# A change to a kernel

A Trainium2 kernel in Tile. Each change is traced through the code before it is run; then its result is given, and at the end why.

## The inputs

From the reference program:

~~~python
D_MODEL = 1024
BATCH = 1
SEQ = 1024
DEPTH = 1
DEC_BATCH = 1
DEC_SEQ = 64
PAST_LEN = 512
CHUNK = 64
Q_BLOCK = 128
NORM_EPS = 1e-6
SSM_D_INNER = 2 * D_MODEL
SSM_HEAD_DIM = 64
SSM_HEADS = SSM_D_INNER // SSM_HEAD_DIM
SSM_GROUPS = 4
SSM_HEADS_PER_GROUP = SSM_HEADS // SSM_GROUPS
SSM_D_STATE = 128
SSM_CONV = 4
SSM_CONV_DIM = SSM_D_INNER + 2 * SSM_GROUPS * SSM_D_STATE
DT_MIN = 1e-3
DT_MAX = 1e-1
ATT_HEADS = 8
ATT_HEAD_DIM = 64
ATT_QK_WIDTH = 2 * ATT_HEADS * ATT_HEAD_DIM
ATT_V_WIDTH = ATT_HEADS * 2 * ATT_HEAD_DIM
ROPE_THETA = 500000.0
ROT_DIM = ATT_HEAD_DIM // 4
D_FF = 2816
FFN_CONV = 3
IN_SIZES = (SSM_D_INNER, SSM_CONV_DIM, SSM_HEADS, ATT_QK_WIDTH, ATT_QK_WIDTH, ATT_V_WIDTH, D_MODEL, D_MODEL)
IN_WIDTH = sum(IN_SIZES)
kernel_name = "hybrid_ssd_diffattn_convffn_stream_step"
~~~

The reference program's inputs, by name, type and shape:

~~~text
x_prompt: float32 [1, 1024, 1024]
x_sample: float32 [1, 64, 1024]
cache_k: float32 [1, 1, 512, 16, 64]
cache_v: float32 [1, 1, 512, 8, 128]
state_ssm: float32 [1, 1, 32, 64, 128]
state_ssm_conv: float32 [1, 1, 3, 3072]
state_ffn_conv: float32 [1, 1, 2, 2816]
norm_mix_w: float32 [1, 1024]
w_in: float32 [1, 1024, 10272]
ssm_conv_w: float32 [1, 4, 3072]
ssm_conv_b: float32 [1, 3072]
ssm_dt_bias: float32 [1, 32]
ssm_a_log: float32 [1, 32]
ssm_d: float32 [1, 32]
ssm_norm_w: float32 [1, 2048]
q_norm_w: float32 [1, 64]
k_norm_w: float32 [1, 64]
lambda_q1: float32 [1, 64]
lambda_k1: float32 [1, 64]
lambda_q2: float32 [1, 64]
lambda_k2: float32 [1, 64]
subln_w: float32 [1, 128]
w_branch_ssm: float32 [1, 2048, 1024]
w_branch_attn: float32 [1, 1024, 1024]
w_out: float32 [1, 1024, 1024]
norm_ffn_w: float32 [1, 1024]
w_up: float32 [1, 1024, 5632]
ffn_conv_w: float32 [1, 3, 2816]
ffn_conv_b: float32 [1, 2816]
w_down: float32 [1, 2816, 1024]
~~~

## The kernel

This version passes the check below. Parts that the changes do not touch are left out, as marked.

~~~python
# ... lines 1 to 6 stand in the diff
from concourse._compat import with_exitstack
F32 = mybir.dt.float32
R32 = mybir.dt.float32r
AF = mybir.ActivationFunctionType
ALU = mybir.AluOpType
AX = mybir.AxisListType
PSUM = bass.MemoryType.PSUM
DRAM = bass.MemoryType.DRAM
P = 128
D = 1024
KT = D // P
TP, TS = 1024, 64
T = TP + TS
PAST = 512
WIDE = ((0, 384), (384, 384), (768, 320))
# ... lines 22 to 25 left out
FT = DFF // P
NORM = (128, 256, 192, 192, 192, 128)
LN_EXP = "natural_log_exp_and_others"
DOWN = (8, 6, 8)
QW = T // 4
ROWS = dict(fa=8, fb=8, fu=4, fs=2, fp=3, fh=2)
PARTS = ("b11", "t2", "b21", "t3", "t1", "t4", "b22")
FPADW = 2 + TP + 2 + TS
# ... lines 34 to 40 stand in the diff
QR = 10
QSQ = 1
NXR = 4
NSQ = 3
QUICK = 400
AT = 4
AHEAD_IN = 100
AHEAD = 100
# ... lines 49 to 64 stand in the diff
N_PRM = 836
@with_exitstack
def hybrid_layer(ctx: ExitStack, tc: tile.TileContext, xT, prm, cst, rope, wvd, win, wbs, wba, wout, wup, wdn,
                 ckT, cv, st0, yT, kT, v, ssm, conv, ffn):
    nc = tc.nc
    V, S, G, PE = nc.vector, nc.scalar, nc.gpsimd, nc.tensor
    act = S.activation
    load = nc.sync.dma_start
    dram = ctx.enter_context(tc.tile_pool(name="dram", bufs=1, space=DRAM))
    cp = ctx.enter_context(tc.tile_pool(name="cp", bufs=1))
# ... lines 75 to 80 stand in the diff
    x_sc = scratch("x_sc", [3 * D, T])
    o_sc, y_sc = scratch("o_sc", [2 * D, T]), scratch("y_sc", [2 * D, T])
    z_sc, g_sc = scratch("z_sc", [2 * D, T]), scratch("g_sc", [2 * D, T])
    a_sc = scratch("a_sc", [32, T])
    x1_sc, x2_sc, x3_sc = (scratch(n, [D, T]) for n in ("x1_sc", "x2_sc", "x3_sc"))
    h_sc = scratch("h_sc", [DFF, T])
    par = cp.tile([P, N_PRM], F32, name="par")
    con = cp.tile([P, 4 * P], F32, name="con")
    ident, ones, tri, blk = (con[:, i * P : (i + 1) * P] for i in range(4))
    eps_t = cp.tile([P, 1], F32, name="eps_t")
    V.memset(eps_t, EPS)
    def col(o):
        return par[:, o : o + 1]
    pm = ctx.enter_context(tc.tile_pool(name="pm", bufs=2, space=PSUM))
    more, at_bank = (None, 0), 0
    def acc(w):
        nonlocal at_bank
        pool, n = more
        at_bank = (at_bank + 1) % (n + 2)
        pool, tag = (pool, "mx") if at_bank < n else (pm, "mm")
        t = pool.tile([P, 512], F32, name=tag, tag=tag)
        return t[:, :w]
    wp = tc.alloc_tile_pool(name="wp", bufs=1, side="right")
    xn_pool = tc.alloc_tile_pool(name="xn", bufs=1, side="right")
    xn = [xn_pool.tile([P, KT, T], R32, name=f"xn_{u}") for u in ("hi", "lo")]
    bx = None
    def rows_by_part(name):
        return [[bx.tile([P, KT, w], R32, name=f"{name}_{u}{x}", tag=f"{u}{x}") for u in ("hi", "lo")]
                for x, (c, w) in enumerate(WIDE)]
    extra, turn, ahead, quick = None, 0, AHEAD_IN, QUICK
    def weights(block, k, m, pool=None):
        nonlocal turn
# ... lines 113 to 121 stand in the diff
            S.copy(hi, w)
            V.tensor_tensor(out=lo, in0=w, in1=hi, op=ALU.subtract)
        return hi, lo
    def product(ps, terms):
        n = len(terms)
        for i, (a_hi, a_lo, b_hi, b_lo) in enumerate(terms):
            PE.matmul(ps, a_hi, b_hi, start=i == 0, stop=False)
            PE.matmul(ps, a_hi, b_lo, start=False, stop=False)
            PE.matmul(ps, a_lo, b_hi, start=False, stop=i == n - 1)
    def project(block, evac):
        w_hi, w_lo = weights(block, KT, P)
        for c, w in WIDE:
            ps = acc(w)
            product(ps, [(w_hi[:, k], w_lo[:, k], *(t[:, k, c : c + w] for t in xn)) for k in range(KT)])
            with tc.high_priority(quick or ahead):
                evac(ps, c, w)
            yield
    def branch(stage, side, src, wts, gates, adds, out):
        parts = rows_by_part("b")
        for (c, w), (hi, lo) in zip(WIDE, parts):
# ... lines 142 to 150 left out
        for ms in TURNS:
            wt = [weights(wts[m], KT, P) for m in ms]
            for (c, w), (hi, lo) in zip(WIDE, parts):
                for m, (w_hi, w_lo) in zip(ms, wt):
# ... lines 155 to 159 left out
                    to = beside[0] if beside else side()[:, :w]
# ... lines 161 to 176 left out
    def run(gen):
        for _ in gen:
            pass
    def rstd_of(pool, out, mean, w, tag, scale=1.0, top=384, t=None):
        t = t or [pool.tile([P, top], F32, name=f"{tag}{i}", tag=f"{tag}{i}") for i in range(2)]
        u, r = (x[: out.shape[0], :w] for x in t)
        act(u, mean, AF.Ln, bias=eps_t[: out.shape[0]], scale=scale)
        act(r, u, AF.Exp, scale=-0.5)
        act(u, r, AF.Square, scale=math.sqrt(0.5 * scale))
# ... lines 186 to 194 stand in the diff
    more = s1.enter_context(tc.tile_pool(name="psx", bufs=3, space=PSUM)), 3
# ... lines 196 to 204 stand in the diff
        for x, w in enumerate(NORM):
            xc = nx.tile([P, KT, max(NORM)], F32, name="xc", tag="xc", bufs=3)
            ps = stat(w)
            for k in range(KT):
                load(out=xc[:, k, :w], in_=xT[:, k, c : c + w])
                if x == 0 and k == 3:
# ... lines 211 to 215 left out
            for k in range(KT):
                sq = nx.tile([P, max(NORM)], F32, name="nsq", tag="nsq", bufs=NSQ)
# ... lines 218 to 222 left out
            rs = nx.tile([P, max(NORM)], F32, name="nrs", tag="nrs", bufs=2)
# ... lines 224 to 231 left out
    def staged(name):
        return st.tile([P, 384], F32, name=name, tag="zr", bufs=ZR)
    def values(f, dt=None, pools=(None, None), out=staged):
        m = 256 if dt is None else 272
        w2 = [weights(win[B_V + 2 * f - 4 + u] if dt is None else wvd[2 * f + u], 4, m, pools[u]) for u in range(2)]
        for i in range(9):
            n = min(P, T - i * P)
            ps = acc(m)[:n]
            hi, lo = (t[:, :, P * i : P * i + n] for t in xn)
            product(ps, [(hi[:, k], lo[:, k],
                          w2[k // 4][0][:, k % 4], w2[k // 4][1][:, k % 4]) for k in range(KT)])
            vo = out("vo")[:, :256]
            with tc.high_priority(quick or ahead):
                S.copy(vo[:n], ps[:, :256])
                if dt is not None:
                    V.tensor_tensor(out=dt[:n, i, 16 * f : 16 * f + 16], in0=ps[:, 256:],
                                    in1=par[:n, O_DTB + 16 * f : O_DTB + 16 * f + 16], op=ALU.add)
# ... lines 249 to 318 stand in the diff
            u = dtw
            act(e, u, AF.Abs)
            act(e, e, AF.Exp, scale=-1.0)
            V.tensor_scalar_add(t, e, 2.0)
            V.reciprocal(t, t)
            V.tensor_tensor(out=t, in0=t, in1=e, op=ALU.mult)
            V.tensor_tensor(out=t2, in0=t, in1=t, op=ALU.mult)
# ... lines 326 to 336 left out
            pa = stat(288)
            PE.matmul(pa, tri, flat(da), start=True, stop=True)
            V.tensor_scalar(flat(nacum), pa, -1.0, None, ALU.mult)
            pl = stat(288)
            PE.matmul(pl, ones, flat(da), start=True, stop=True)
            act(flat(decs), pl, AF.Exp)
# ... lines 343 to 349 stand in the diff
                    n = min(P, T - i * P)
                    PE.matmul(pf[:32, i * P - c : i * P - c + n], da[:n, i], tri[:n, :n], start=True, stop=True)
# ... lines 352 to 366 stand in the diff
        return [t[:, half(kh), QW * q : QW * (q + 1)] for t in xn]
    def split(hi, lo, src):
        S.copy(hi, src)
# ... lines 370 to 387 stand in the diff
        yield own(s2)
        yield own(q12)
        G.tensor_tensor(out=q21, in0=q11, in1=q21, op=ALU.subtract)
        yield own(q21)
        t = [wp.tile([P, WMAX], R32, name=n, tag=n, bufs=2) for n in ("w_hi", "w_lo")]
        for i, src in enumerate((s1, q22)):
            hi, lo = (x[:, 512 * i : 512 * i + 512] for x in t)
            split(hi, lo, src)
            yield hi, lo
        G.tensor_tensor(out=s2, in0=q12, in1=s2, op=ALU.subtract)
# ... lines 398 to 450 stand in the diff
            self.t = {}
            self.u1, self.u2 = (couple(mrow("fu", n)) for n in ("u1", "u2"))
        def at(self, r, h):
            if (r, h) not in self.t:
# ... lines 455 to 460 stand in the diff
        def take(self, r, h, s, ps, u):
            t = self.at(r, h)[:, QW * s : QW * (s + 1)]
            if u is None:
                act(t, ps, AF.Silu)
            else:
                V.tensor_tensor(out=t, in0=ps, in1=u[:, s], op=ALU.add)
            if s == 1:
                t = self.at(r, h)[:, : 2 * QW]
                if u is not None:
                    act(t, t, AF.Silu)
                load(out=z_sc[P * self.f[r] : P * (self.f[r] + 1), 2 * QW * h : 2 * QW * (h + 1)], in_=t)
    class Conv(Rows):
        def made(self, r, h):
            t = self.t[r, h]
            if h == 0:
                G.memset(t[:, 0:3], 0.0)
            else:
                o = O_CS + 3 * self.f[r]
                G.tensor_copy(t[:, 483:486], par[:, o : o + 3])
        def take(self, r, h, s, ps, u):
            t = self.at(r, h)
            for o, d, n in ((0, 3 + QW * s, QW),) if (h, s) != (1, 1) else ((0, 3 + QW, 208), (208, 486, 64)):
                if u is None:
                    S.copy(t[:, d : d + n], ps[:, o : o + n])
                else:
                    V.tensor_tensor(out=t[:, d : d + n], in0=ps[:, o : o + n], in1=u[:, s, o : o + n], op=ALU.add)
            if s == 1:
                if h == 0:
                    G.tensor_copy(self.at(r, 1)[:, 0:3], t[:, 544:547])
                    self.convolve(r, 0)
                    if r == 1:
                        self.convolve(r, 1)
                elif r == 0:
                    self.convolve(r, 1)
        def convolve(self, r, h):
            f, t, n = self.f[r], self.at(r, h), 544 + 3 * h
            if h == 1:
                G.tensor_copy(conv_o[:, f, 0:3], t[:, 480:483])
                G.tensor_copy(conv_o[:, f, 3:6], t[:, 547:550])
            cc = mrow("cc", "cc")[:, :n]
            cw = lambda i: col(O_CW + 4 * f + i)
            act(cc, t[:, :n], AF.Identity, bias=col(O_CB + f), scale=cw(0))
            for i in range(1, 4):
                V.scalar_tensor_tensor(cc, t[:, i : i + n], cw(i), cc, ALU.mult, ALU.add)
# ... lines 505 to 512 stand in the diff
            if start:
                banks[key, s] = acc(QW)
            ps, w, b = banks[key, s], left[p], X[PARTS[p], s]
            for k in range(4):
                c = slice(P * k, P * (k + 1))
                for i, (x, y) in enumerate(((0, 0), (0, 1), (1, 0))):
                    PE.matmul(ps, w[x][:, c], b[y][:, k], start=start and k == i == 0, stop=k == 3 and i == 2,
                              skip_group_check=not start)
            return ps
        at = yield
        for _ in range(14):
            p, s = at
            if p == 0:
                S.copy(u1[:, s], pile("a", p, s, True))
            elif p == 1:
                V.tensor_tensor(out=u2[:, s], in0=pile("b", p, s, True), in1=u1[:, s], op=ALU.add)
            elif p == 2:
                to.take(0, 0, s, pile("a", p, s, False), None)
            elif p == 3:
                V.tensor_tensor(out=u1[:, s], in0=pile("b", p, s, False), in1=u1[:, s], op=ALU.add)
            elif p == 4:
                to.take(1, 1, s, pile("c", p, s, True), u1)
            elif p == 5:
                to.take(1, 0, s, pile("d", p, s, True), u1)
            else:
# ... lines 538 to 565 stand in the diff
        for j in tiles:
            def evac(ps, c, w):
                gt = staged("gt")[:, :w]
                act(gt, ps, AF.Tanh, scale=0.5)
# ... lines 570 to 580 stand in the diff
          tc.tile_pool(name="psc", bufs=1, space=PSUM) as psc, tc.tile_pool(name="psa", bufs=1, space=PSUM) as pa):
        def head_tiles(h):
            def fetch(name, n, b, parts):
                t = ak.tile([P, n], R32, name=name, tag=name, bufs=b)
                for lo, src in parts:
                    load(out=t[lo : lo + src.shape[0]].bitcast(F32), in_=src)
                return t
            by_head = lambda d: [d.rearrange("(x h) t -> h x t", h=16)[2 * h + c] for c in range(2)]
            q, k, ck = by_head(q_st), by_head(k_st), by_head(c_st)
# ... lines 590 to 600 left out
        def attend(h, i, tiles, o_t, ssq, s0):
# ... lines 602 to 606 left out
            both = None
            sc = []
            for c in range(2):
                if nk <= 512:
                    if both is None:
                        both = psc.tile([P, 1024], F32, name="sc", tag="sc", bufs=2)
# ... lines 613 to 616 left out
                for a in range(0, nk, 512):
                    b = min(512, nk - a)
                    if i < 8:
                        r_hi, r_lo = kh_t[c][:, a : a + b], kl_t[c][:, a : a + b]
                    elif a == 0:
                        r_hi, r_lo = ch_t[c], cl_t[c]
                    else:
# ... lines 624 to 630 stand in the diff
                    V.tensor_reduce(out=mx[:n, c : c + 1], in_=ps[:n, :nk], axis=AX.X, op=ALU.max, negate=True)
            if both is not None:
                b3 = both.rearrange("p (c k) -> p c k", c=2)
                V.memset(b3[0:64, :, nk - 64 : nk], NEG)
                V.tensor_reduce(out=mx[:n], in_=b3[:n, :, :nk], axis=AX.X, op=ALU.max, negate=True)
            pr = []
            for c in range(2):
                p_t = at.tile([P, 1024], F32, name="p_t", tag="p_t", bufs=4)
                dst = s0[:n, i : i + 1] if c == 0 else sm[:n, 0:1]
                act(p_t[:n, :nk], sc[c][:n, :nk], AF.Exp, bias=mx[:n, c : c + 1], accum_out=dst)
                pr.append(p_t)
# ... lines 642 to 648 stand in the diff
                pt = pa.tile([P, 512], F32, name="pt", tag="pt", bufs=2)
                a4 = at.tile([P, 512], F32, name="a_t", tag="a_t", bufs=AT)
                a_t.append(a4)
                full = 0
                for b in range(b0, min(nb, b0 + 4)):
                    kw = min(P, nk - b * P)
                    PE.transpose(pt[:kw, (b - b0) * P : (b - b0) * P + n], pr[1][:n, b * P : b * P + kw], ident[:n, :n])
# ... lines 656 to 677 left out
        def head_out(h, o_t, ssq, s0):
            ms, rs, t0, t1 = (at.tile([P, 9], F32, name=n, tag=n, bufs=2) for n in ("ms", "ors", "on0", "on1"))
# ... lines 680 to 688 left out
            for b0 in range(0, 9, 4):
                pt = pa.tile([P, 512], F32, name="pt2", tag="pt", bufs=2)
                top = min(9, b0 + 4)
# ... lines 692 to 701 left out
        tiles = head_tiles(0)
# ... lines 703 to 712 left out
        V.tensor_tensor(out=nlam, in0=lam[:, 1:2], in1=lam[:, 0:1], op=ALU.subtract)
        V.tensor_scalar_add(nlam, nlam, -LAMBDA_INIT)
        late = []
        for h in range(8):
            if h:
                tiles = head_tiles(h)
            o_t = at.tile([P, 9, P], F32, name="o_t", tag="o_t", bufs=2)
            ssq = at.tile([P, 9], F32, name="ssq", tag="ssq", bufs=2)
            s0 = at.tile([P, 9], F32, name="s0", tag="s0", bufs=2)
            V.memset(ssq, 1.0)
            V.memset(s0, 1.0)
# ... lines 724 to 743 stand in the diff
            four = slice(4 * P * g, 4 * P * (g + 1))
            for u in range(2):
                load(out=t[:, u, :w], in_=x_sc[P * (16 + 4 * u + g) : P * (17 + 4 * u + g), c : c + w])
            for d, src in ((t[:, 2:, :w], x_sc), (z, z_sc)):
                load(out=d, in_=src[four, c : c + w].rearrange("(j p) t -> p j t", p=P))
            return t[:, 0:2], t[:, 2:6], z
        def front(g, ch, o, bx, xs):
            L = P if ch < 8 else TS
            c0, cs = P * ch, slice(o, o + L)
            h8 = slice(8 * g, 8 * g + 8)
# ... lines 754 to 760 left out
            for j in range(4):
                PE.transpose(tr[:L, P * j : P * (j + 1)], xs[:, j, cs], ident)
            cb = psi.tile([P, 512], F32, name="cb", tag="cb")
            PE.transpose(cb[:L, 0:P], bx[:, 0, cs], ident)
            PE.matmul(cb[:L, P : P + L], bx[:, 0, cs], bx[:, 1, cs], start=True, stop=True)
            b_cb = sp.tile([P, 2 * P], F32, name="b_cb", tag="b_cb", bufs=3)
            S.copy(b_cb[:L, : P + L], cb[:L, : P + L])
# ... lines 768 to 774 stand in the diff
            V.tensor_tensor(out=bc[:L, :, :L], in0=bc[:L, :, :L], in1=b_cb[:L, P : P + L].unsqueeze(1).to_broadcast([L, 8, L]), op=ALU.mult)
            return L, cs, bc, e2, b_cb, xdt, xw
        def back(g, ch, bx, y, state, start, L, cs, bc, e2, b_cb, xdt, xw):
            h8 = slice(8 * g, 8 * g + 8)
            yi = psi.tile([P, 4, P], F32, name="yi", tag="yi")
# ... lines 780 to 811 left out
        def normed(g, c, w, xs, zt, y):
            rows = slice(4 * P * g, 4 * P * (g + 1))
            part = lambda d: d[rows, c : c + w].rearrange("(j p) t -> p j t", p=P)
            ps = psi.tile([P, 512], F32, name="gst", tag="cb")[:, :w]
            PE.matmul(ps, ones, zt[:, 0], start=True, stop=True)
            rs = sp.tile([P, 384], F32, name="grs", tag="grs", bufs=2)[:, :w]
# ... lines 818 to 825 left out
        def scan():
# ... lines 827 to 829 left out
            def begin(i, g, c, w, o):
                return front(g, (c + o) // P, o, *got[i][:2])
            coming = begin(*steps[0])
            for n, (i, g, c, w, o) in enumerate(steps):
                now, coming = coming, begin(*steps[n + 1]) if n + 1 < len(steps) else None
# ... lines 835 to 859 left out
        def side():
            return bs.tile([P, 384], F32, name="b_g", tag="b_r", bufs=BR)
        def branch_tiles():
# ... lines 863 to 866 left out
            bs = tc.alloc_tile_pool(name="bs", bufs=1, side="right")
# ... lines 868 to 871 left out
        bs, filler = None, chain(filler, branch_tiles())
        for i in scan():
            fill(SCAN_STEPS)
        load(out=conv, in_=conv_o)
# ... lines 876 to 879 left out
    def unit(pool, tag):
# ... lines 881 to 893 left out
    rows = tc.alloc_tile_pool(name="rw", bufs=1)
# ... lines 895 to 900 left out
    def row(tag, name, dt=F32):
        return rows.tile([P, 2 * QW + 4 * (tag in ("fb", "fp"))], dt, name=name, tag=tag, bufs=ROWS[tag])
    def couple(t):
        return t[:, : 2 * QW].rearrange("p (a t) -> p a t", a=2)
    def split(hi, lo, src):
        S.copy(hi, src)
        V.tensor_tensor(out=lo, in0=src, in1=hi, op=ALU.subtract)
    x1 = [[] for _ in range(4)]
# ... lines 909 to 911 left out
    def output(m, quarters):
        if quarters[0] != 3:
            kept[m] = weights(wout[m], KT, P)
        w_hi, w_lo = kept[m]
        for q in quarters:
            cs = slice(QW * q, QW * (q + 1))
# ... lines 918 to 929 left out
            else:
                sq = row("fh", "sq")[:, :QW]
                act(sq, x, AF.Square)
                G.tensor_tensor(out=sums[q], in0=sums[q], in1=sq, op=ALU.add)
    def norm(q):
        ps = psf.tile([P, 512], F32, name="st2", tag="st2")[:, :QW]
        PE.matmul(ps, ones, sums[q], start=True, stop=True)
        t = [row("fu", "n2") for _ in range(2)]
        rs = t[1][:, :QW]
# ... lines 939 to 943 left out
    def part(name, s, src):
        hi, lo = B[name, s] = [unit(*at) for at in home[name, s]]
        for j in range(2):
            js = slice(2 * j, 2 * j + 2)
            split(hi[:, js], lo[:, js], src[j])
    def differences(s, eng):
        b11, b21, b12, b22 = x1[s][:2], x1[s][2:], x1[2 + s][:2], x1[2 + s][2:]
        t2 = [couple(row("fs", "t2")) for _ in range(2)]
        for j in range(2):
            eng.tensor_tensor(out=b11[j], in0=b12[j], in1=b11[j], op=ALU.subtract)
        for j in range(2):
            V.tensor_tensor(out=t2[j], in0=b22[j], in1=b11[j], op=ALU.subtract)
        part("t2", s, t2)
        for j in range(2):
            G.tensor_tensor(out=b12[j], in0=b22[j], in1=b12[j], op=ALU.subtract)
        part("t1", s, b11)
        part("t3", s, b12)
        for j in range(2):
            V.tensor_tensor(out=b21[j], in0=b21[j], in1=t2[j], op=ALU.subtract)
        part("t4", s, b21)
        part("b22", s, b22)
    def left_parts(f):
        a = []
        for r in range(2):
            w = wp.tile([P, WMAX], F32, name="w_f", tag="w_f", bufs=2)
# ... lines 969 to 971 left out
        s1, s2 = (row("fs", n)[:, :512] for n in ("ws1", "ws2"))
        G.tensor_tensor(out=s1, in0=q21, in1=q22, op=ALU.add)
        G.tensor_tensor(out=s2, in0=s1, in1=q11, op=ALU.subtract)
# ... lines 975 to 981 left out
        G.tensor_tensor(out=q21, in0=q11, in1=q21, op=ALU.subtract)
        yield own(q21)
        t = [wp.tile([P, WMAX], R32, name=n, tag=n, bufs=2) for n in ("w_hi", "w_lo")]
        for i, src in enumerate((s1, q22)):
# ... lines 986 to 988 left out
        G.tensor_tensor(out=s2, in0=q12, in1=s2, op=ALU.subtract)
        hi, lo = (wp.tile([P, WMAX], R32, name=n, tag=n, bufs=2)[:, :512] for n in ("w_hi", "w_lo"))
# ... lines 991 to 1007 left out
    left = {0: list(left_parts(0))}
    coming = left_parts(1)
# ... lines 1010 to 1016 left out
        hi, lo = (unit(*at) for at in home[name, s])
# ... lines 1018 to 1052 left out
        at = yield
        for _ in range(14):
# ... lines 1055 to 1092 left out
    early = [(p, s) for p in (0, 2) for s in range(2)]
    rest = [[(p, s) for s in range(2) for p in (1, 3, 4, 5, 6)], [(p, s) for p in (1, 3, 4, 5, 6) for s in range(2)]]
    for at in early:
# ... lines 1096 to 1098 left out
    for _ in range(2):
        more_left(1)
    for at in early:
        pairs[1].send(at)
    for i, at in enumerate(rest[0]):
# ... lines 1104 to 1108 left out
        coming = left_parts(f + 1) if f + 1 < FT else iter(())
# ... lines 1110 to 1119 left out
    load(out=ffn, in_=ffn_o)
# ... lines 1121 to 1157 left out
    win = np.concatenate([blocks(by_dim(q)), blocks(by_dim(k)), vb, blocks(z), blocks(xbc), blocks(gs), blocks(ga)])
# ... lines 1159 to 1184 left out
    rope = np.stack([tab(np.cos), tab(np.sin)], 1)
# ... lines 1186 to 1199 left out
    yT, kT, v, ssm, conv, ffn = got
# ... lines 1201 to 1204 left out
    st = ssm.reshape(2, P, 32, 64).transpose(0, 2, 3, 1)
# ... lines 1206 to 1210 left out
def kernel(**inputs):
# ... lines 1212 to 1218 left out
    for name, a in pack(inputs).items():
        arrays[f"in_{name}_dram"] = a
        args.append(nc.dram_tensor(f"in_{name}_dram", a.shape, _mybir.dt.from_np(a.dtype), kind="ExternalInput").ap())
    for i, (shape, dtype) in enumerate(_OUTS):
        dt = _mybir.dt.from_np(_np.dtype(dtype))
        args.append(nc.dram_tensor(f"out_{i}_dram", shape, dt, kind="ExternalOutput").ap())
# ... lines 1225 to 1228 left out
~~~

## The check

Each version is built for the chip and then run in the instruction-level simulator with its race detector on. The run must end, and the outputs must be finite and agree with the reference within bounds. A version can fail by a data race, a semaphore race, a deadlock, NaN or inf, wrong values, a read of memory that it has not written, or a refusal by the build. The simulator fills memory that was never written with NaN and refuses most reads of bytes that still belong to an earlier tile. Tile gives a tile its slot at its first write; tiles of one tag take their slots in the order in which the code first writes them, while other ready work may be reordered; a deadlock over slots is found when the kernel is built.

## Change 1, to the kernel above

~~~diff
--- before.py
+++ after.py
@@ -1,6 +1,6 @@
 import math
 from itertools import chain
-from contextlib import ExitStack
+from contextlib import ExitStack, nullcontext
 import concourse.bass as bass
 import concourse.tile as tile
 from concourse import mybir
@@ -34,7 +34,8 @@
 FCONVW = FPADW - 2
 CONV_TILES = 24
 B_Q, B_K, B_V, B_Z, B_X, B_G = 0, 8, 16, 20, 36, 60
-WMAX = 4 * (256 + 16)
+WMAX = 1024
+WDT = 4 * (256 + 16)
 ATT_ORDER = (7, 0, 6, 1, 5, 2, 8, 4, 3)
 BR = 11
 TURNS = ((0, 1), (2,), (3,), (4,), (5,), (6, 7))
@@ -49,16 +50,22 @@
 ZR = 3
 LAST = 200
 GATES_AHEAD = 6
-ATT_STEPS = 0.53
-SCAN_STEPS = 1.08
-MID = dict(fa=8, fs=2, fu=4, pr=6, cc=4)
+ATT_STEPS = 0.48
+SCAN_STEPS = 1.12
+LEFT = dict(fa=8, fs=2)
+MID = dict(fu=4, pr=6, cc=4, ss=2, fr=2)
 MIDW = 552
+HALF = T // 2
 def group(g):
     return 16 + g, 20 + g, *range(4 * g, 4 * g + 4)
 CONV = [f for g in range(4) for f in group(g)]
-PAIRS = [p for i in range(4) for p in (("c", CONV[6 * i], CONV[6 * i + 1]), ("z", 4 * i, 4 * i + 1),
-                                       ("c", CONV[6 * i + 2], CONV[6 * i + 3]),
-                                       ("c", CONV[6 * i + 4], CONV[6 * i + 5]), ("z", 4 * i + 2, 4 * i + 3))]
+SEVENS = "qcqzqcq" + "zczc" + "kckckck" + "zczczc" + "cczz"
+def sevens():
+    at = dict(q=0, k=0, z=0, c=0)
+    for kind in SEVENS:
+        i = at[kind]
+        at[kind] += 2
+        yield (kind, CONV[i], CONV[i + 1]) if kind == "c" else (kind, i, i + 1)
 O_MIX, O_FFN, O_CW, O_CB, O_SN, O_D = 0, 8, 16, 112, 136, 152
 O_QN, O_KN, O_FW, O_FB, O_CS = 168, 176, 184, 250, 272
 O_FS, O_DTB, O_AL, O_SUB, O_LAM = 344, 388, 420, 452, 580
@@ -75,6 +82,9 @@
     def scratch(name, shape, dt=F32):
         return dram.tile(shape, dt, name=name, tag=name)
     b_sc = scratch("b_sc", [2 * P, 4 * T // 2])
+    t_sc = scratch("t_sc", [2 * P, 4 * T // 2])
+    r_sc = {n: scratch(f"r_{n}", [D, T]) for n in "qk"}
+    d_sc = scratch("d_sc", [P, 4 * 288])
     q_st, k_st = (scratch(n, [2 * D, T]) for n in ("q_st", "k_st"))
     c_st = scratch("c_st", [2 * D, PAST])
     m_sc, n_sc = scratch("m_sc", [D, T]), scratch("n_sc", [D, T])
@@ -113,9 +123,10 @@
         if pool is None:
             turn = (turn + 1) % 3
         p, b = (pool, 1) if pool is not None else (extra, 1) if extra is not None and turn == 0 else (wp, 2)
-        w = p.tile([P, WMAX], F32, name="w_f", tag="w_f", bufs=b)
-        hi = p.tile([P, WMAX], R32, name="w_hi", tag="w_hi", bufs=b)
-        lo = p.tile([P, WMAX], R32, name="w_lo", tag="w_lo", bufs=b)
+        top = WMAX if p is wp else WDT
+        w = p.tile([P, top], F32, name="w_f", tag="w_f", bufs=b)
+        hi = p.tile([P, top], R32, name="w_hi", tag="w_hi", bufs=b)
+        lo = p.tile([P, top], R32, name="w_lo", tag="w_lo", bufs=b)
         w, hi, lo = (t[:, : k * m].rearrange("p (k m) -> p k m", k=k) for t in (w, hi, lo))
         with tc.high_priority(ahead):
             load(out=w, in_=block.rearrange("p (k m) -> p k m", k=k))
@@ -186,9 +197,6 @@
         V.scalar_tensor_tensor(u, mean, EPS / scale, u, ALU.add, ALU.mult)
         V.scalar_tensor_tensor(out, u, -1.5, r, ALU.add, ALU.mult)
     dq = tc.alloc_tile_pool(name="dq", bufs=1)
-    nacum, decs = (dq.tile([P, 9, 32], F32, name=n) for n in ("nacum", "decs"))
-    dtt = dq.tile([P, 2, 9, 32], F32, name="dtt")
-    dt_tok, dtw = dtt[:, 0], dtt[:, 1]
     conv_o = dq.tile([P, CONV_TILES, 6], F32, name="conv_o")
     s1 = ExitStack()
     ps1 = s1.enter_context(tc.tile_pool(name="ps1", bufs=1, space=PSUM))
@@ -196,9 +204,12 @@
     def stat(w):
         t = ps1.tile([P, 512], F32, name="st", tag="st", bufs=3)
         return t[:, :w]
+    extra = tc.alloc_tile_pool(name="wx1", bufs=1, side="right")
     st = tc.alloc_tile_pool(name="st", bufs=1, side="right")
-    extra = tc.alloc_tile_pool(name="wx1", bufs=1, side="right")
-    first = tc.alloc_tile_pool(name="wx0", bufs=1, side="right")
+    dp = tc.alloc_tile_pool(name="dp", bufs=1, side="right")
+    dts = dp.tile([P, 4, 9, 32], F32, name="dts")
+    nacum, decs, dt_tok, dtw = (dts[:, i] for i in range(4))
+    first = [tc.alloc_tile_pool(name=f"wx0{i}", bufs=1, side="right") for i in range(3)]
     with tc.tile_pool(name="nx", bufs=1) as nx:
         S.preload_act_table_set(LN_EXP)
         c = 0
@@ -249,70 +260,16 @@
             load(out=v[P * i : P * i + n, 256 * f : 256 * (f + 1)], in_=vo[:n])
             yield
     V.memset(dtw[TS:, 8], 0.0)
-    two = [values(0, dtw), values(1, dtw, (extra, first))]
+    two = [values(0, dtw, (extra, first[0])), values(1, dtw, first[1:])]
     for _ in range(9):
         for u in two:
             next(u)
     quick = None
-    first.release()
+    for p in first[::-1]:
+        p.release()
+    tu = tc.alloc_tile_pool(name="tu", bufs=1)
+    tt = tc.alloc_tile_pool(name="tt", bufs=1)
     with tc.tile_pool(name="qk", bufs=1) as qk:
-        rp = qk.tile([P, 2, T], F32, name="rp")
-        load(out=rp, in_=rope)
-        wq8 = qk.tile([P, 8], F32, name="wq8")
-        V.tensor_scalar_mul(wq8, par[:, O_QN : O_QN + 8], 0.125)
-        def row(name, w=T):
-            t = qk.tile([P, T], F32, name=name, tag="qr", bufs=QR)
-            return t[:, :w]
-        def split_out(src, j, n, to):
-            hi = qk.tile([P, T], R32, name="qh", tag="qh", bufs=2)[:, :n]
-            lo = qk.tile([P, T], R32, name="ql", tag="ql", bufs=2)[:, :n]
-            S.copy(hi, src)
-            V.tensor_tensor(out=lo, in0=src, in1=hi, op=ALU.subtract)
-            for u, t in enumerate((hi, lo)):
-                load(out=to[D * u + P * j : D * u + P * (j + 1), :], in_=t.bitcast(F32))
-        def heads(blk0, wcol, to, plain):
-            ss = row("ss")
-            rows = [row("qr") for _ in range(KT)]
-            def block(j):
-                r = rows[j]
-                def evac(ps, c, w):
-                    S.copy(r[:, c : c + w], ps)
-                    if j == 0:
-                        act(ss[:, c : c + w], ps, AF.Square)
-                    else:
-                        sq = qk.tile([P, 384], F32, name="qsq", tag="qsq", bufs=QSQ)
-                        act(sq[:, :w], ps, AF.Square)
-                        V.tensor_tensor(out=ss[:, c : c + w], in0=ss[:, c : c + w], in1=sq[:, :w], op=ALU.add)
-                return project(win[blk0 + j], evac)
-            tiles = [block(j) for j in range(KT)]
-            run(chain(*tiles))
-            rs = qk.tile([P, T], F32, name="qrs", tag="qrs")
-            for c, w in WIDE:
-                ps = stat(w)
-                PE.matmul(ps, blk, ss[:, c : c + w], start=True, stop=True)
-                rstd_of(qk, rs[:, c : c + w], ps, w, "qn", 1.0 / 64)
-            def finish(j):
-                if plain is not None:
-                    load(out=plain[P * j : P * (j + 1), :], in_=rows[j])
-                split_out(rows[j], j, T, to)
-            for j in range(2, KT):
-                V.scalar_tensor_tensor(rows[j], rows[j], wcol(j), rs, ALU.mult, ALU.mult)
-                finish(j)
-            for j in range(2):
-                V.scalar_tensor_tensor(rows[j], rows[j], wcol(j), rs, ALU.mult, ALU.mult)
-            for c in (0, T // 2):
-                cs = slice(c, c + T // 2)
-                t1 = qk.tile([P, T // 2], F32, name="t1", tag="t1")
-                t2 = qk.tile([P, T // 2], F32, name="t2", tag="t2")
-                x1, x2, co, si = rows[0][:, cs], rows[1][:, cs], rp[:, 0, cs], rp[:, 1, cs]
-                V.tensor_tensor(out=t1, in0=x2, in1=si, op=ALU.mult)
-                V.tensor_tensor(out=t2, in0=x1, in1=si, op=ALU.mult)
-                V.tensor_tensor(out=x1, in0=x1, in1=co, op=ALU.mult)
-                V.tensor_tensor(out=x1, in0=x1, in1=t1, op=ALU.subtract)
-                V.tensor_tensor(out=x2, in0=x2, in1=co, op=ALU.mult)
-                V.tensor_tensor(out=x2, in0=x2, in1=t2, op=ALU.add)
-            for j in range(2):
-                finish(j)
         def steps():
             small = lambda n: qk.tile([P, 9, 32], F32, name=n, tag=n)
             da, e, t, t2 = (small(n) for n in ("da", "de", "dt", "dt2"))
@@ -343,7 +300,7 @@
             V.tensor_tensor(out=flat(dtw), in0=pl, in1=flat(nacum), op=ALU.add)
             act(dtw, dtw, AF.Exp)
             V.tensor_tensor(out=dtw, in0=dtw, in1=dt_tok, op=ALU.mult)
-            af = row("af")[:32]
+            af = qk.tile([P, T], F32, name="af")[:32]
             for c, w in WIDE:
                 pf = stat(512)
                 for i in range(c // P, -(-(c + w) // P)):
@@ -352,15 +309,8 @@
                 V.tensor_copy(af[:, c : c + w], pf[:32, :w])
             load(out=a_sc, in_=af)
         steps()
-        heads(B_Q, lambda j: wq8[:, j : j + 1], q_st, None)
-        for j in range(KT):
-            ck = row("ck", PAST)
-            load(out=ck, in_=ckT[P * j : P * (j + 1), :])
-            split_out(ck, j, PAST, c_st)
-        heads(B_K, lambda j: col(O_KN + j), k_st, kT)
-    extra.release()
-    extra = None
-    st.release()
+        load(out=d_sc, in_=dts.rearrange("p a b c -> p (a b c)"))
+    dp.release()
     def half(h):
         return slice(0, 4) if h == 0 else slice(4, 8)
     def quarter(kh, q):
@@ -370,18 +320,74 @@
         V.tensor_tensor(out=lo, in0=src, in1=hi, op=ALU.subtract)
     def couple(t):
         return t[:, : 2 * QW].rearrange("p (a t) -> p a t", a=2)
-    def left_blocks(b0, b1, row):
+    X = {}
+    for s in range(2):
+        X["b11", s], X["b21", s], X["b22", s], X["t1", s] = quarter(0, s), quarter(1, s), quarter(1, 2 + s), quarter(0, 2 + s)
+        for n in ("t2", "t3", "t4"):
+            X[n, s] = [tu.tile([P, 4, QW], R32, name=f"{n}{s}{u}") for u in range(2)]
+    def differences(s, j):
+        js = slice(2 * j, 2 * j + 2)
+        def trow(name, dt=F32):
+            return couple(tt.tile([P, 2 * QW], dt, name=name, tag=name, bufs=1 + (name == "f11")))
+        def whole(name, kh, q, eng):
+            t = trow(name)
+            hi, lo = (x[:, js].bitcast(F32) for x in quarter(kh, q))
+            eng.tensor_tensor(out=t, in0=hi, in1=lo, op=ALU.add)
+            return t
+        def part(n, src):
+            hi, lo = X[n, s]
+            split(hi[:, js], lo[:, js], src)
+        f12, f11 = whole("f12", 0, 2 + s, V), whole("f11", 0, s, G)
+        V.tensor_tensor(out=f11, in0=f12, in1=f11, op=ALU.subtract)
+        f22 = whole("f22", 1, 2 + s, V)
+        t2 = trow("t2f")
+        V.tensor_tensor(out=t2, in0=f22, in1=f11, op=ALU.subtract)
+        part("t2", t2)
+        G.tensor_tensor(out=f12, in0=f22, in1=f12, op=ALU.subtract)
+        part("t3", f12)
+        f21 = whole("f21", 1, s, G)
+        V.tensor_tensor(out=f21, in0=f21, in1=t2, op=ALU.subtract)
+        part("t4", f21)
+        hi, lo = trow("t1h", R32), trow("t1l", R32)
+        split(hi, lo, f11)
+        for u, t in enumerate((hi, lo)):
+            o = HALF * 2 * j + QW * s
+            d = t_sc[P * u : P * (u + 1), HALF * 2 * j : HALF * (2 * j + 2)].rearrange("p (a t) -> p a t", a=2)
+            load(out=d[:, :, QW * s : QW * (s + 1)], in_=t.bitcast(F32))
+    for s in range(2):
+        for j in range(2):
+            differences(s, j)
+    for u in range(2):
+        load(out=b_sc[P * u : P * (u + 1), :].rearrange("p (a t) -> p a t", a=4), in_=xn[u][:, :4, HALF:].bitcast(F32))
+    for f in (2, 3):
+        run(values(f))
+    tt.release()
+    s1.close()
+    st.release()
+    extra.release()
+    extra = None
+    lp = tc.alloc_tile_pool(name="lp", bufs=1)
+    mid = tc.alloc_tile_pool(name="mid", bufs=1, side="right")
+    def fourth(src):
+        for u in range(2):
+            load(out=xn[u][:, :4, HALF:].bitcast(F32), in_=src[P * u : P * (u + 1), :].rearrange("p (a t) -> p a t", a=4))
+    fourth(t_sc)
+    def mrow(tag, name, dt=F32):
+        return mid.tile([P, MIDW], dt, name=name, tag=tag, bufs=MID[tag])
+    def left_blocks(b0, b1):
+        def row(tag, name, dt=F32):
+            return lp.tile([P, 512], dt, name=name, tag=tag, bufs=LEFT[tag])
         a = []
         for b in (b0, b1):
             w = wp.tile([P, WMAX], F32, name="w_f", tag="w_f", bufs=2)
-            load(out=w[:, :1024], in_=b)
-            a += [w[:, :512], w[:, 512:1024]]
+            load(out=w, in_=b)
+            a += [w[:, :512], w[:, 512:]]
         q11, q12, q21, q22 = a
-        s1, s2 = (row("fs", n)[:, :512] for n in ("ws1", "ws2"))
+        s1, s2 = (row("fs", n) for n in ("ws1", "ws2"))
         G.tensor_tensor(out=s1, in0=q21, in1=q22, op=ALU.add)
         G.tensor_tensor(out=s2, in0=s1, in1=q11, op=ALU.subtract)
         def own(src):
-            hi, lo = (row("fa", n, R32)[:, :512] for n in ("wh", "wl"))
+            hi, lo = (row("fa", n, R32) for n in ("wh", "wl"))
             split(hi, lo, src)
             return hi, lo
         yield own(q11)
@@ -398,53 +404,63 @@
         hi, lo = (wp.tile([P, WMAX], R32, name=n, tag=n, bufs=2)[:, :512] for n in ("w_hi", "w_lo"))
         split(hi, lo, s2)
         yield hi, lo
-    tu = tc.alloc_tile_pool(name="tu", bufs=1)
-    mid = tc.alloc_tile_pool(name="mid", bufs=1)
-    def mrow(tag, name, dt=F32):
-        return mid.tile([P, MIDW], dt, name=name, tag=tag, bufs=MID[tag])
-    X = {}
-    for s in range(2):
-        X["b11", s], X["b21", s], X["b22", s], X["t1", s] = quarter(0, s), quarter(1, s), quarter(1, 2 + s), quarter(0, 2 + s)
-        for n in ("t2", "t3", "t4"):
-            X[n, s] = [tu.tile([P, 4, QW], R32, name=f"{n}{s}{u}") for u in range(2)]
-    for u in range(2):
-        for k in range(4):
-            load(out=b_sc[P * u : P * (u + 1), T // 2 * k : T // 2 * (k + 1)], in_=xn[u][:, k, T // 2 :].bitcast(F32))
-    def differences(s, j, late):
-        js = slice(2 * j, 2 * j + 2)
-        def whole(tag, kh, q, eng):
-            t = couple(mrow(tag, "xf"))
-            hi, lo = (x[:, js].bitcast(F32) for x in quarter(kh, q))
-            eng.tensor_tensor(out=t, in0=hi, in1=lo, op=ALU.add)
-            return t
-        def part(n, src):
-            hi, lo = X[n, s]
-            split(hi[:, js], lo[:, js], src)
-        f12, f11 = whole("pr", 0, 2 + s, V), whole("fa", 0, s, G)
-        V.tensor_tensor(out=f11, in0=f12, in1=f11, op=ALU.subtract)
-        f22 = whole("pr", 1, 2 + s, V)
-        t2 = couple(mrow("cc", "t2"))
-        V.tensor_tensor(out=t2, in0=f22, in1=f11, op=ALU.subtract)
-        part("t2", t2)
-        G.tensor_tensor(out=f12, in0=f22, in1=f12, op=ALU.subtract)
-        part("t3", f12)
-        f21 = whole("cc", 1, s, G)
-        V.tensor_tensor(out=f21, in0=f21, in1=t2, op=ALU.subtract)
-        part("t4", f21)
-        late.append((f11, s, js))
-    late = []
-    for s in range(2):
-        for j in range(2):
-            differences(s, j, late)
-    for f in (2, 3):
-        run(values(f, out=lambda n: mrow("fu", n)))
-    for src, s, js in late:
-        hi, lo = X["t1", s]
-        split(hi[:, js], lo[:, js], src)
-    s1.close()
     psb = ExitStack()
     more = psb.enter_context(tc.tile_pool(name="psb", bufs=6, space=PSUM)), 6
     ahead = AHEAD
+    wq8 = dq.tile([P, 8], F32, name="wq8")
+    V.tensor_scalar_mul(wq8, par[:, O_QN : O_QN + 8], 0.125)
+    class Heads:
+        def __init__(self, kind):
+            self.kind, self.n, self.ss = kind, 0, {}
+            self.to, self.plain = (q_st, None) if kind == "q" else (k_st, kT)
+        def wcol(self, j):
+            return wq8[:, j : j + 1] if self.kind == "q" else col(O_KN + j)
+        def keep(self, j, h, t):
+            load(out=r_sc[self.kind][P * j : P * (j + 1), HALF * h : HALF * (h + 1)], in_=t)
+        def squares(self, h, t):
+            if h not in self.ss:
+                self.ss[h] = mrow("ss", "ss")[:, :HALF]
+                act(self.ss[h], t, AF.Square)
+            else:
+                sq = mrow("cc", "sq")[:, :HALF]
+                act(sq, t, AF.Square)
+                G.tensor_tensor(out=self.ss[h], in0=self.ss[h], in1=sq, op=ALU.add)
+        def rotated(self, h, x1, x2):
+            co, si, t1, t2 = (mrow("cc", n)[:, :HALF] for n in ("co", "si", "t1", "t2"))
+            for i, t in enumerate((co, si)):
+                load(out=t, in_=rope[:, i, HALF * h : HALF * (h + 1)])
+            for i, x in enumerate((x1, x2)):
+                act(x, x, AF.Copy, scale=self.wcol(i))
+            V.tensor_tensor(out=t1, in0=x2, in1=si, op=ALU.mult)
+            V.tensor_tensor(out=t2, in0=x1, in1=si, op=ALU.mult)
+            V.tensor_tensor(out=x1, in0=x1, in1=co, op=ALU.mult)
+            V.tensor_tensor(out=x1, in0=x1, in1=t1, op=ALU.subtract)
+            V.tensor_tensor(out=x2, in0=x2, in1=co, op=ALU.mult)
+            V.tensor_tensor(out=x2, in0=x2, in1=t2, op=ALU.add)
+            for i, x in enumerate((x1, x2)):
+                self.keep(i, h, x)
+        def finish(self):
+            for h in range(2):
+                for s in range(2):
+                    at = self.ss[h][:, QW * s : QW * (s + 1)]
+                    ps = acc(QW)
+                    PE.matmul(ps, blk, at, start=True, stop=True)
+                    rstd_of(mid, at, ps, QW, "qn", 1.0 / 64, t=[mrow("cc", "qn") for _ in range(2)])
+            for h in range(2):
+                for j in range(KT):
+                    x = mrow("fr", "raw")[:, :HALF]
+                    load(out=x, in_=r_sc[self.kind][P * j : P * (j + 1), HALF * h : HALF * (h + 1)])
+                    if j < 2:
+                        V.tensor_tensor(out=x, in0=x, in1=self.ss[h], op=ALU.mult)
+                    else:
+                        V.scalar_tensor_tensor(x, x, self.wcol(j), self.ss[h], ALU.mult, ALU.mult)
+                    if self.plain is not None:
+                        load(out=self.plain[P * j : P * (j + 1), HALF * h : HALF * (h + 1)], in_=x)
+                    hi, lo = (mrow("cc", n, R32)[:, :HALF] for n in ("qh", "ql"))
+                    split(hi, lo, x)
+                    for u, t in enumerate((hi, lo)):
+                        load(out=self.to[D * u + P * j : D * u + P * (j + 1), HALF * h : HALF * (h + 1)], in_=t.bitcast(F32))
+                    yield
     class Rows:
         def __init__(self, f, g):
             self.f = (f, g)
@@ -455,6 +471,25 @@
                 self.t[r, h] = mrow("pr", "pre")
                 self.made(r, h)
             return self.t[r, h]
+    class Headed(Rows):
+        def __init__(self, f, g, of):
+            super().__init__(f, g)
+            self.of = of
+        def made(self, r, h):
+            pass
+        def take(self, r, h, s, ps, u):
+            t = self.at(r, h)[:, QW * s : QW * (s + 1)]
+            if u is None:
+                S.copy(t, ps)
+            else:
+                V.tensor_tensor(out=t, in0=ps, in1=u[:, s], op=ALU.add)
+            if s == 1:
+                t = self.at(r, h)[:, :HALF]
+                self.of.squares(h, t)
+                if self.f[0] > 0:
+                    self.of.keep(self.f[r], h, t)
+                elif (1 - r, h) in self.t:
+                    self.of.rotated(h, *(self.at(i, h)[:, :HALF] for i in range(2)))
     class Gated(Rows):
         def made(self, r, h):
             pass
@@ -505,8 +540,7 @@
             act(cc, cc, AF.Silu)
             for o, d, w in ((0, 0, 544),) if h == 0 else ((0, 544, 480), (483, TP, 64)):
                 load(out=x_sc[P * f : P * (f + 1), d : d + w], in_=cc[:, o : o + w])
-    def seven(kind, f, g, left):
-        to = (Conv if kind == "c" else Gated)(f, g)
+    def seven(to, left):
         u1, u2 = to.u1, to.u2
         banks = {}
         def pile(key, p, s, start):
@@ -538,28 +572,42 @@
                 to.take(0, 1, s, pile("c", p, s, False), u2)
             at = yield
     def blocks_of(kind, f, g):
-        b = B_X if kind == "c" else B_Z
-        return left_blocks(win[b + f], win[b + g], mrow)
+        b = dict(q=B_Q, k=B_K, z=B_Z, c=B_X)[kind]
+        return left_blocks(win[b + f], win[b + g])
+    def cached():
+        for j in range(KT):
+            ck = mrow("fr", "ck")[:, :PAST]
+            load(out=ck, in_=ckT[P * j : P * (j + 1), :])
+            hi, lo = (mrow("cc", n, R32)[:, :PAST] for n in ("qh", "ql"))
+            split(hi, lo, ck)
+            for u, t in enumerate((hi, lo)):
+                load(out=c_st[D * u + P * j : D * u + P * (j + 1), :], in_=t.bitcast(F32))
+            yield
+    heads = {n: Heads(n) for n in "qk"}
     both = [(p, s) for p in range(7) for s in range(2)]
-    early, rest = [(p, s) for p in (0, 2) for s in range(2)], [(p, s) for p in (1, 3, 4, 5, 6) for s in range(2)]
-    left = list(blocks_of(*PAIRS[0]))
-    for n, at in enumerate(PAIRS):
-        coming = blocks_of(*PAIRS[n + 1]) if n + 1 < len(PAIRS) else iter(())
+    begin = [(p, s) for p in (0, 2, 1, 3, 5, 4, 6) for s in range(2)]
+    order = list(sevens())
+    left, finishing = list(blocks_of(*order[0])), iter(())
+    for n, (kind, f, g) in enumerate(order):
+        coming = blocks_of(*order[n + 1]) if n + 1 < len(order) else iter(())
         nxt = []
-        u = seven(*at, left)
+        u = seven(Conv(f, g) if kind == "c" else Gated(f, g) if kind == "z" else Headed(f, g, heads[kind]), left)
         next(u)
-        for p, s in (early + rest if n == 0 else both):
+        for p, s in begin if n == 0 else both:
             u.send((p, s))
             if s == 1:
                 nxt += [x for x in [next(coming, None)] if x is not None]
-            if n + 1 == len(PAIRS) and (p, s) == (4, 1):
-                for x in range(2):
-                    for k in range(4):
-                        load(out=xn[x][:, k, T // 2 :].bitcast(F32), in_=b_sc[P * x : P * (x + 1), T // 2 * k : T // 2 * (k + 1)])
+                next(finishing, None)
+            if n + 1 == len(order) and (p, s) == (4, 1):
+                fourth(b_sc)
         left = nxt + list(coming)
+        if kind in heads and f == 6:
+            finishing = heads[kind].finish() if kind == "q" else chain(heads[kind].finish(), cached())
+    assert next(finishing, None) is None
     psb.close()
     more = None, 0
     mid.release()
+    lp.release()
     tu.release()
     st = tc.alloc_tile_pool(name="st", bufs=1, side="right")
     def gate_tiles(tiles):
@@ -570,11 +618,12 @@
                 load(out=g_sc[P * j : P * (j + 1), c : c + w], in_=gt)
             yield from project(win[B_G + j], evac)
     filler, spare = gate_tiles(range(15, -1, -1)), 0.0
-    def fill(rate):
+    def fill(rate, behind=None):
         nonlocal spare
         spare += rate
         while spare >= 1:
-            next(filler, None)
+            with tc.issue_after(behind) if behind is not None else nullcontext():
+                next(filler, None)
             spare -= 1
     fill(GATES_AHEAD)
     with (tc.tile_pool(name="ak", bufs=1) as ak, tc.tile_pool(name="at", bufs=1) as at,
@@ -624,7 +673,7 @@
                         r_hi, r_lo = kh_t[c][:, TP:T], kl_t[c][:, TP:T]
                     lhs = q_t[c][:, P * i : P * i + n]
                     PE.matmul(ps[:n, a : a + b], lhs, r_hi, start=True, stop=False)
-                    PE.matmul(ps[:n, a : a + b], lhs, r_lo, start=False, stop=True)
+                    at_pe = PE.matmul(ps[:n, a : a + b], lhs, r_lo, start=False, stop=True).ins
                 if both is None:
                     if i < 8:
                         V.memset(ps[0:64, nk - 64 : nk], NEG)
@@ -642,7 +691,7 @@
             V.reciprocal(sm[:n, 1:2], sm[:n, 0:1])
             V.scalar_tensor_tensor(sm[:n, 1:2], sm[:n, 1:2], nlam[:n], s0[:n, i : i + 1], ALU.mult, ALU.mult)
             V.scalar_tensor_tensor(pr[1][:n, :nk], pr[1][:n, :nk], sm[:n, 1:2], pr[0][:n, :nk], ALU.mult, ALU.add)
-            yield
+            yield at_pe
             a_t = []
             nb = -(-nk // P)
             for b0 in range(0, nb, 4):
@@ -724,20 +773,23 @@
             last = None
             for x, i in enumerate(ATT_ORDER):
                 unit = attend(h, i, tiles, o_t, ssq, s0)
-                next(unit)
+                behind = next(unit)
                 if last is not None:
                     run(last)
                 last = unit
                 for f in late:
                     f()
                 late = []
-                fill(ATT_STEPS)
+                fill(ATT_STEPS, behind)
             run(last)
             late = [lambda h=h, o=o_t, q=ssq, s=s0: head_out(h, o, q, s)]
         late[0]()
     with (tc.tile_pool(name="sin", bufs=1) as sin, tc.tile_pool(name="sp", bufs=1) as sp,
           tc.tile_pool(name="psi", bufs=1, space=PSUM) as psi, tc.tile_pool(name="pss", bufs=1, space=PSUM) as pss):
         more = psi, 1
+        dts = sp.tile([P, 4, 9, 32], F32, name="dts")
+        nacum, decs = (dts[:, i] for i in range(2))
+        load(out=dts, in_=d_sc.rearrange("p (a b c) -> p a b c", a=4, b=9))
         def fetch(g, c, w):
             t = sin.tile([P, 6, 384], F32, name="in", tag="in", bufs=2)
             z = sin.tile([P, 4, 384], F32, name="zin", tag="zin", bufs=2)[:, :, :w]
@@ -768,7 +820,7 @@
             xx = sp.tile([P, 2, 8, 64], F32, name="xx", tag="xx", bufs=2)
             xdt, xw = xx[:, 0], xx[:, 1]
             tr3 = tr[:L].rearrange("p (e q) -> p e q", e=8).unsqueeze(1).to_broadcast([L, 2, 8, 64])
-            V.tensor_tensor(out=xx[:L], in0=tr3, in1=dtt[:L, :, ch, h8].unsqueeze(3).to_broadcast([L, 2, 8, 64]), op=ALU.mult)
+            V.tensor_tensor(out=xx[:L], in0=tr3, in1=dts[:L, 2:, ch, h8].unsqueeze(3).to_broadcast([L, 2, 8, 64]), op=ALU.mult)
             G.affine_select(bc[:L, :, :L], bc[:L, :, :L], [[0, 8], [1, L]], ALU.is_ge, -1e30, base=0, channel_multiplier=-1)
             for e in range(8):
                 act(bc[:L, e, :L], bc[:L, e, :L], AF.Exp, bias=nacum[:L, ch, 8 * g + e : 8 * g + e + 1])
~~~

### Trace

1. The hunks in order.
- Imports and constants: `nullcontext`; `WMAX` 1024, `WDT` 1088; `LEFT`, new `MID` (adds `ss`=2, `fr`=2), `HALF`=544, `SEVENS`.
- DRAM scratch `t_sc`, `r_sc`, `d_sc`.
- `weights`: width by pool.
- `dts` in pool `dp`; three `first` pools; both dt calls of `values` get named pools.
- The q/k block goes; `af` gets its own tile; `dts` is stored to `d_sc`.
- `differences` moves up into pool `tt`; t1 travels through `t_sc` and `fourth`; `left_blocks` uses `lp`.
- `Heads`, `Headed`, `cached`, new order `begin`, generator `finishing`.
- `fill` uses `issue_after`; `attend` yields `at_pe`.
- The scan reloads `dts`.

2. `SEVENS` has 7+4+7+6+4 = 28 letters. q: 4. k: 4. z: 1+2+0+3+2 = 8, which gives 16 tiles. c: 2+2+3+3+2 = 12, which gives 24 tiles. The last q seven (f=6) is n=6, leaving 21 sevens of 7 `next(finishing)` calls for 16 yields. The last k seven is n=17; 10 sevens give 70 calls for 24 yields. q's generator ends in n=9, before its replacement. The assert holds.

3. Weight widths. dt calls need 4*272 = 1088; their pools `extra`, `first[0..2]` are not `wp`, so `top = WDT`. `values(2)`, `values(3)` need 4*256 = 1024 and `project` 8*128 = 1024, both within `WMAX`. Do `values(2,3)` starve `extra` (bufs 1)? `turn` goes 1, 2 (`wp`, `wp`), then 0, 1 (`extra`, `wp`). The third `wp` tile waits only for the matmuls of `values(2)`, written earlier.

4. `dts`. `V.memset(dtw[TS:, 8], 0.0)` and `values` fill `dtw`; `nacum` and `decs` are written flat over 288 columns. The writes of `dt_tok` stand in lines left out. The store carries 4*288 columns into `d_sc` `[P, 4*288]`. The reload has the same order, and `dts[:L, 2:, ch, h8]` is (dt_tok, dtw), as `dtt` was.

5. `t_sc` and `fourth`. For (s, j), `d[:, :, QW*s : QW*(s+1)]` covers k = 2j, 2j+1, columns 272s.. of each 544 row. Four calls fill all 2176 columns for both u. `fourth(t_sc)` writes `xn[u][:, :4, HALF:]`, whose columns 544+272s are `quarter(0, 2+s)` = `X["t1", s]`. The save to `b_sc` and the reads of `values(2,3)` come earlier in program order on the tracked tile `xn`. The restore follows (4,1), the last use of t1. The DMA goes through `.bitcast(F32)`, F32 to F32, so no cast is asked of the SP queue.

6. Order `begin` = 0,2,1,3,5,4,6. p3 adds into `u1` before p5 and p4 read it; "c" starts at p4 before p6; p2 follows p0 on "a". With `at_bank` over 8 banks (6 `mx`, 2 `mm`), order[0] is q, f=0, `Headed`.

7. When does `rotated` fire? The condition is `elif (1 - r, h) in self.t` at s == 1. In `begin`: p2 takes (0,0); (1,0) is absent. p5 takes (1,0), s=1, (0,0) present: rotate h=0 with both rows complete. p4 takes (1,1); (0,1) absent. p6 takes (0,1): rotate h=1. For k f=0 (n=11, order `both`): p2 (0,0), p4 (1,1), p5 (1,0) rotates, p6 (0,1) rotates. `Headed.made` creates no other row early. `squares` reads each row before the in-place scale and rotation, in program order, so `ss` sums raw squares.

8. Arithmetic. Before: (x·w·rs) rotated. Now: x·w rotated, then times rs in `finish` for j<2. rs depends on partition and column, the same tile for rows 0 and 1, so it commutes with the rotation. `act(x, x, AF.Copy, scale=self.wcol(i))` takes a [128,1] pointer scale. The Trainium skill (ScalarE activation tables) says scale and bias may be per-partition SBUF pointers, and that Copy gets its own operand handling in the back end without stating a limit. The operand is a legal F32 SBUF column, and `wq8` is written just above the class.

9. `rstd_of` with `out` = `mean`'s source: the matmul reads `at`, the last op writes `at` from `u`, `r`; `mean` is the PSUM `ps`. The write follows the read. Width 272 fits `MIDW` 552.

10. Does `acc(QW)` inside `finish` break a live bank? The first `next(finishing)` comes after (0,1) of the next seven and runs four `acc` calls. Allocation order in that seven: a0, a1, f1, f2, f3, f4, b0, b1, c0, c1, d0, d1. a lives until p2, b until p3, c until p6. Eight consecutive allocations hold 6 `mx` and 2 `mm`. At b1 the eight are a0..b1; earlier tiles (previous d, c) are done. The previous seven's c0, c1 are freed by its p6, earlier in program order. c0 is allocated at p4, after a and b are finished. At most a0, a1, b0, b1, and later c0, c1, are long-lived, and a tag tile waits only on older ones of its tag. `mm` with two slots: within any eight consecutive allocations only two are `mm`, so a third finds a free slot at the latest once those at least eight back are finished, as they are by then. For b1 of this seven the one eight back is the previous seven's d1, released at its p5. No cycle follows.

11. Tag `ss`, bufs 2. q holds two tiles from n=0 until its `finish` ends in n=9 (7+7+2 calls over n=7,8,9). k first writes `ss` at n=11, after that in program order. The slots are free.

12. Tag `cc`, bufs 4. `rotated` needs co, si, t1, t2 together: exactly 4. First writes: co, si (DMA), t1, t2. The earlier `sq` is released by the GpSimd add. `finish` makes four pairs of `qn`, each released after its last op. `hi`, `lo` are freed by their stores before the yield's successors need them. No `cc` tile is held over a yield, so a `convolve` tile waits only on earlier work. Tag `fr` (2) behaves alike. `fu` holds u1, u2 of two sevens: 4.

13. `r_sc`: every (j, h) is written by `keep`, directly for f>0 or through `rotated` for rows 0, 1, before `finish` begins; it is a Tile DRAM tile, so the reads depend on the writes. `kT`, `q_st`, `c_st` get all 8 row blocks and both halves.

14. SBUF at the early peak, bytes per partition: `xn` 69632; `wp` 3*2*4096 = 24576; `extra` 13056; `st` 4608; `dp` 4608; three `first` 39168; `cp` about 5400; `nx` xc 24576 plus nsq 3072, nrs 2048: about 191 KB without the tiles left out, under the 208 KiB. With `tu` (12*4352 = 52224), `tt` (8*2176 = 17408) and `qk` (4352 + 4*1152 plus tiles left out): about 201 KB against 212992. In the sevens: 99600 fixed + 52224 + `lp` 20480 + `mid` 18*2208 = 39744, plus `dq` about 640: 212,700. In bytes: `cp` 3344 padded 3360 + 2048 + 32 = 5440; 5440+24576+69632 = 99648; +52224+20480+39744 = 212096; `conv_o` 576, `wq8` 32: 212704. That is 288 under 212992. Before the change: `wp` 26112, `mid` 24*2208 = 52992, `dq` 4608+576, total 211,584. The new sum is 1120 larger and still fits by the printed tiles. `wq8` joins `dq` after pools were opened above it; `dq` is still open there, and a tile's address is symbolic until scheduling.

15. Release order. Right side: `first` reversed, `dp`, `st`, `extra`, then `mid`: last in, first out. Left: `qk`, `tt`, then `lp`, `tu`.

16. `issue_after(behind)` adds edges from filler matmuls to `at_pe`, which precedes them in program order; `at_pe` waits on no tile that the filler holds, so these edges close no cycle here. `at_pe` is set in every `attend`.

17. Weighing. No certain fault appears. The thinnest margin is SBUF at 288 bytes, then the pointer scale on Copy. The riskiest new access is the overwrite of `xn[:, :4, HALF:]` by `fourth(t_sc)`, closed by the earlier `b_sc` save and `fourth(b_sc)` after (4,1). The version is expected to pass.

Verdict before the run: it passes the check (chance of passing: 62 in 100).

### Result

The version passed the check.

## Why change 1 passed

A near version produced NaN or inf:

~~~text
NonfiniteError: c_st_67 has 32768 nan elements, 100%
~~~

From that version to this one:

~~~diff
--- before.py
+++ after.py
@@ -575,4 +575,13 @@
         b = dict(q=B_Q, k=B_K, z=B_Z, c=B_X)[kind]
         return left_blocks(win[b + f], win[b + g])
+    def cached():
+        for j in range(KT):
+            ck = mrow("fr", "ck")[:, :PAST]
+            load(out=ck, in_=ckT[P * j : P * (j + 1), :])
+            hi, lo = (mrow("cc", n, R32)[:, :PAST] for n in ("qh", "ql"))
+            split(hi, lo, ck)
+            for u, t in enumerate((hi, lo)):
+                load(out=c_st[D * u + P * j : D * u + P * (j + 1), :], in_=t.bitcast(F32))
+            yield
     heads = {n: Heads(n) for n in "qk"}
     both = [(p, s) for p in range(7) for s in range(2)]
@@ -594,5 +603,5 @@
         left = nxt + list(coming)
         if kind in heads and f == 6:
-            finishing = heads[kind].finish()
+            finishing = heads[kind].finish() if kind == "q" else chain(heads[kind].finish(), cached())
     assert next(finishing, None) is None
     psb.close()
~~~

The weak place is the removed `qk` block. Besides the two `heads` calls it held a loop that loaded `ckT` and ran `split_out(ck, j, PAST, c_st)`. `head_tiles` still reads that scratch through `by_head(c_st)`, so a new writer is needed before attention.

The writer is `cached()`. For j = 0 to 7 and u = 0, 1 it stores rows `D * u + P * j` onward at width `PAST`: 16 blocks of 128 rows, all 2048 rows of `[2 * D, PAST]`. It runs only through `chain(heads[kind].finish(), cached())` after the last k seven (n=17). The ten sevens left give 70 `next(finishing, None)` calls for 16 + 8 = 24 yields, so it ends before attention is traced, and Tile orders the reads of the DRAM tile after its writes.

The near version has neither `cached()` nor the chain, so nothing writes `c_st`. The rule is the check's: memory never written holds NaN. Hence `c_st_67 has 32768 nan elements, 100%`; 32768 is 64 × 512, likely the hi or the lo half of one 128 × 512 `by_head(c_st)` view fetched in `head_tiles`. On a chip that read would take whatever the scratch held (not run). The pass settles nothing about the chip.

The trace in hindsight. The forecast was right. Steps 2 and 13 decided it: 24 yields against 70 calls, and `c_st` fully written; step 13 did not name `cached()` as the writer.

Step 10 holds: the cycle is six `mx` on six slots, then two `mm` on two, so when a tile of either tag is allocated, the one eight allocations back is finished by then in program order. Step 14's "about 201 KB" matches the printed tiles: 99648 + 13056 + 4608 + 4608 + 52224 + 17408 + 8960 + 608 = 201120; tiles in left-out lines are not counted. Step 4 (`dt_tok`) rested on left-out lines; step 14's 212992 limit took the approximate 208 KiB of usable SBUF per partition as exact. The result settles SBUF fit, bank rotation and the pointer scale on Copy for the build and simulator.

To carry over. When a change deletes a block and rebuilds it as generators, list every DRAM scratch the block wrote, find the new writer of each, and count that the calls driving the generator reach its last yield before the first reader.
